# A change to a kernel

A Trainium2 kernel in Tile for eight cores. Each change is traced through the code before it is run; then its result is given, and at the end why.

## The inputs

From the reference program:

~~~python
D_MODEL = 1024
BATCH = 1
SEQ = 256
DEPTH = 2
D_MIX = D_MODEL
GLA_WIDTH = D_MODEL // 4
N_GLA_HEADS = 4
GLA_DV = GLA_WIDTH // N_GLA_HEADS
GLA_DK = GLA_DV // 2
GLA_Q = N_GLA_HEADS * GLA_DK
GLA_V = N_GLA_HEADS * GLA_DV
GLA_RANK = 16
GATE_TEMP = 16.0
GLA_CHUNK = 64
DIFF_WIDTH = D_MODEL // 2
DIFF_DQK = 64
N_DIFF_HEADS = DIFF_WIDTH // (2 * DIFF_DQK)
DIFF_DV = 2 * DIFF_DQK
DIFF_QK = N_DIFF_HEADS * 2 * DIFF_DQK
DIFF_V = N_DIFF_HEADS * DIFF_DV
Q_BLOCK = 128
NUM_BUCKETS = 32
MAX_DISTANCE = 128
CONV_CH = D_MODEL // 4
CONV_K = 31
D_FF = 2816
PLE_DIM = 256
NORM_EPS = 1e-6
IN_SPLIT_SIZES = (GLA_Q, GLA_Q, GLA_V, GLA_V, GLA_RANK, GLA_RANK,
                  DIFF_QK, DIFF_QK, DIFF_V, CONV_CH, CONV_CH)
D_IN = GLA_Q * 2 + GLA_V * 2 + GLA_RANK * 2 + DIFF_QK * 2 + DIFF_V + CONV_CH * 2
kernel_name = "hybrid_gla_diffattn_conformer_encoder"
~~~

The reference program's inputs, by name, type and shape, before any split over the cores:

~~~text
x: bfloat16 [1, 256, 1024]
p: bfloat16 [2, 1, 256, 256]
ffn1_norm: bfloat16 [2, 1024]
ffn1_w_gate: bfloat16 [2, 1024, 2816]
ffn1_w_up: bfloat16 [2, 1024, 2816]
ffn1_w_down: bfloat16 [2, 2816, 1024]
mix_norm: bfloat16 [2, 1024]
w_in: bfloat16 [2, 1024, 2848]
w_out: bfloat16 [2, 1024, 1024]
gla_gk_up_f: bfloat16 [2, 16, 128]
gla_gk_bias_f: bfloat16 [2, 128]
gla_gk_up_b: bfloat16 [2, 16, 128]
gla_gk_bias_b: bfloat16 [2, 128]
gla_out_norm: bfloat16 [2, 64]
diff_q_norm: bfloat16 [2, 64]
diff_k_norm: bfloat16 [2, 64]
diff_lambda: bfloat16 [2, 4, 64]
diff_out_norm: bfloat16 [2, 128]
rel_bias: bfloat16 [32, 4, 2]
conv_dw_w: bfloat16 [2, 31, 256]
conv_dw_b: bfloat16 [2, 256]
conv_norm_g: bfloat16 [2, 256]
conv_norm_b: bfloat16 [2, 256]
ffn2_norm: bfloat16 [2, 1024]
ffn2_w_gate: bfloat16 [2, 1024, 2816]
ffn2_w_up: bfloat16 [2, 1024, 2816]
ffn2_w_down: bfloat16 [2, 2816, 1024]
ple_norm: bfloat16 [2, 1024]
ple_w_gate: bfloat16 [2, 1024, 1024]
ple_w_proj: bfloat16 [2, 256, 1024]
~~~

## The kernel

This version passes the check below. Parts that the changes do not touch are left out, as marked.

~~~python
import math
import numpy as np
import ml_dtypes
import concourse.bass as bass
from concourse import mybir
BF = mybir.dt.bfloat16
F32 = mybir.dt.float32
A = mybir.AluOpType
F = mybir.ActivationFunctionType
AX = mybir.AxisListType
MESH = ("core_a", "core_b", "hbm")
HEAD = ("core_a", "core_b")
G8 = [list(range(8))]
EPS = 1e-6
def input_shard_spec():
    return {
        "x": (None, MESH, None),
        "p": (None, None, MESH, None),
        "ffn1_w_gate": (None, None, MESH),
        "ffn1_w_up": (None, None, MESH),
        "ffn1_w_down": (None, MESH, None),
        "ffn2_w_gate": (None, None, MESH),
# ... lines 23 to 30 left out
def _bucket(rel):
    n = np.abs(rel)
    q = np.log(np.maximum(n, 1).astype(np.float32) / np.float32(8)) / np.float32(math.log(16.0))
    large = 8 + (q.astype(np.float32) * np.float32(8)).astype(np.int32)
    large = np.minimum(large, 15)
    return (rel > 0).astype(np.int32) * 16 + np.where(n < 8, n, large)
def _bf(a):
    return np.ascontiguousarray(np.asarray(a, np.float32).astype(ml_dtypes.bfloat16))
def _constants():
    eye = np.eye(128)
    blk = np.kron(np.eye(2), np.ones((64, 64))) / 64
    rep = np.zeros((128, 128))
    for r in range(32):
        rep[r, r::32] = 1
    mats = np.concatenate(
        [eye, np.full((128, 128), 1 / 1024), np.full((128, 128), 1 / 128), blk, np.full((128, 128), 1 / 256), rep,
         eye - 1 / 256, np.full((128, 128), -1 / 256)], 1)
    oneh = np.zeros((32, 512))
    for i in range(511):
        oneh[_bucket(np.array(255 - i)), i] = 1
    tok = np.arange(256)
    dirs = np.zeros((4, 128, 528))
    part = np.arange(128)
    for i in range(4):
        d, odd = i % 2, i // 2
        for pr in range(2):
            j = 128 * pr + part
            dirs[i, :, 256 * pr:256 * pr + 256] = tok[None, :] >= j[:, None] if d == 0 else tok[None, :] <= j[:, None]
        sg = 1.0 - 2.0 * d
        dirs[i, part, 512 + part // 32 + d] = -sg / 16
        dirs[i, :, 517] = sg / 16
        dirs[i, :, 518] = (part % 32) // 16 == d
        dirs[i, d, 519] = 1
        dirs[i, :, 520 + odd] = 1
        dirs[i, :, 522] = -sg / 16
    return _bf(mats), _bf(oneh), _bf(dirs)
def kernel(tc, ins, outs):
    nc = tc.nc
    pid = nc.partition_id()
    head = pid // 2
    par = pid % 2
    c_mats, c_oneh, c_dirs = _constants()
    d_mats = nc.inline_tensor(c_mats, name="c_mats")
    d_oneh = nc.inline_tensor(c_oneh, name="c_oneh")
    d_dirs = nc.inline_tensor(c_dirs, name="c_dirs")
    d_bias = nc.dram_tensor("bias_scr", [2, 512], BF, kind="Internal")
    import contextlib
    with contextlib.ExitStack() as st:
        cp = st.enter_context(tc.sbuf_pool(name="cp", bufs=1))
        wf = st.enter_context(tc.sbuf_pool(name="wf", bufs=2))
        wm = st.enter_context(tc.sbuf_pool(name="wm", bufs=1))
        ap = st.enter_context(tc.sbuf_pool(name="ap", bufs=2))
        mp = st.enter_context(tc.sbuf_pool(name="mp", bufs=1))
        xp = st.enter_context(tc.sbuf_pool(name="xp", bufs=2))
        pw = st.enter_context(tc.psum_pool(name="pw", bufs=7))
        pj = st.enter_context(tc.psum_pool(name="pj", bufs=1))
        st.enter_context(tc.manual_schedule())
        _body(tc, nc, ins, outs, pid, head, par, cp, wf, wm, ap, mp, xp, pw, pj, d_mats, d_oneh, d_dirs, d_bias)
def _body(tc, nc, ins, outs, pid, head, par, cp, wf, wm, ap, mp, xp, pw, pj, d_mats, d_oneh, d_dirs, d_bias):
    V, S, T, P = nc.vector, nc.scalar, nc.tensor, nc.gpsimd
    mm = T.matmul
    def psum(name):
        return pw.tile([128, 512], F32, name=name, tag="ps")
    def raw(i):
        return i.ins if hasattr(i, "ins") else i
    def after(dma, inst):
        if inst is not None:
            tc.add_manual_dep(raw(dma), raw(inst).name,
                              mybir.DependencyInfo(mybir.DependencyClass.Sync, mybir.DependencyReason.DATA), reason="load slot")
    mats = cp.tile([128, 1024], BF, name="mats")
    xin = cp.tile([32, 1024], BF, name="xin")
    grow = cp.tile([48, 128], BF, name="grow")
    grow0 = cp.tile([16, 128], BF, name="grow0")
    gains = cp.tile([128, 4, 2, 8], BF, name="gains")
    relb = cp.tile([32, 2], BF, name="relb")
    oneh = cp.tile([32, 512], BF, name="oneh")
    nc.sync.dma_start(out=xin[:], in_=ins["x"][0, :, :])
    nc.sync.dma_start(out=mats[:, 0:256], in_=d_mats[:, 0:256])
    S.dma_start(out=grow0[:], in_=ins["ffn1_norm"].rearrange("l (b p) -> (l b) p", b=8))
    ident, o1024, o128, blk64, o256, rep, cen, ncen = (mats[:, 128 * i:128 * i + 128] for i in range(8))
    eps = cp.tile([128, 1], F32, name="eps")
    V.memset(eps[:], EPS)
    weights = {}
    def stage_ffn(l, which):
        wg = wf.tile([128, 8, 352], BF, name="wg", tag="wg")
        wu = wf.tile([128, 8, 352], BF, name="wu", tag="wu")
        wd = wf.tile([128, 3, 1024], BF, name="wd", tag="wd")
        weights[which, l] = (wg, wu, wd)
        def gu(t, k):
            src = ins[f"{which}_w_{k}"][l].rearrange("(b p) f -> p b f", b=8)
            return lambda g, eng=nc.sync: after(eng.dma_start(out=t[:], in_=src), g)
        def down(g, eng=nc.sync):
            src = ins[f"{which}_w_down"][l]
            after(eng.dma_start(out=wd[:, 0:2, :], in_=src[0:256, :].rearrange("(t p) f -> p t f", p=128)), g)
            after(eng.dma_start(out=wd[0:96, 2, :], in_=src[256:352, :]), g)
        return dict(g=gu(wg, "gate"), u=gu(wu, "up"), d=down)
    def stage_mix(l):
        w = ins["w_in"][l].rearrange("(b p) f -> p b f", b=8)
        wo = ins["w_out"][l]
        t = dict(
            gq=wm.tile([128, 8, 32], BF, name="w_gq"), gk=wm.tile([128, 8, 32], BF, name="w_gk"),
            low=wm.tile([128, 8, 32], BF, name="w_low"), go=wm.tile([128, 8, 256], BF, name="w_go"),
            dq=wm.tile([128, 8, 128], BF, name="w_dq"), dk=wm.tile([128, 8, 128], BF, name="w_dk"),
            v=wm.tile([128, 8, 192], BF, name="w_v"), cv=wm.tile([128, 8, 512], BF, name="w_cv"),
            od=wm.tile([128, 4, 1024], BF, name="w_od", tag="w_od"), og=wm.tile([128, 2, 1024], BF, name="w_og"),
            oc=wm.tile([128, 2, 1024], BF, name="w_oc"), gqr=wm.tile([128, 8, 4, 32], BF, name="w_gqr"))
        weights["mix", l] = t
        def ld(dst, src):
            return lambda g: after(nc.sync.dma_start(out=dst, in_=src), g)
        return dict(
            go=ld(t["go"][:], w[:, :, 512:768]),
            low=ld(t["low"][:], w[:, :, 768:800]),
            gq=ld(t["gq"][:], w[:, :, bass.ds(head * 32, 32)]),
            gk=ld(t["gk"][:], w[:, :, bass.ds(head * 32 + 128, 32)]),
            dk=ld(t["dk"][:], w[:, :, bass.ds(head * 128 + 1312, 128)]),
            dq=ld(t["dq"][:], w[:, :, bass.ds(head * 128 + 800, 128)]),
            v0=ld(t["v"][:, :, 0:64], w[:, :, bass.ds(head * 64 + 256, 64)]),
            v1=ld(t["v"][:, :, 64:192], w[:, :, bass.ds(head * 128 + 1824, 128)]),
            ca=ld(t["cv"][:, :, 0:256], w[:, :, 2336:2592]),
            cg=ld(t["cv"][:, :, 256:512], w[:, :, 2592:2848]),
            oc=ld(t["oc"][:], wo[768:1024, :].rearrange("(t p) f -> p t f", p=128)),
            od=ld(t["od"][:], wo[256:768, :].rearrange("(t p) f -> p t f", p=128)),
            og=ld(t["og"][:], wo[0:256, :].rearrange("(t p) f -> p t f", p=128)))
    def stage_ple(l):
        g = wm.tile([128, 8, 1024], BF, name="w_pg", tag="w_pg")
        q = wm.tile([128, 2, 1024], BF, name="w_pp")
        weights["ple", l] = (g, q)
        src = ins["ple_w_gate"][l].rearrange("(b p) f -> p b f", b=8)
        def piece(i):
            return lambda s: after(nc.sync.dma_start(out=g[:, 2 * i:2 * i + 2, :], in_=src[:, 2 * i:2 * i + 2, :]), s)
        out = {f"g{i}": piece(i) for i in range(4)}
        out["q"] = lambda s: after(nc.sync.dma_start(out=q[:], in_=ins["ple_w_proj"][l].rearrange("(b p) f -> p b f", b=2)), s)
        return out
    def run(st, keys, g=None):
        for k in keys.split():
            st[k](g)
    f1 = [None, None]
# ... lines 168 to 176 left out
    cw = cp.tile([68, 256], BF, name="cw")
    nrows = cp.tile([8, 128], BF, name="nrows")
    dirs = cp.tile([128, 528], BF, name="dirs")
    upr = cp.tile([32, 2, 32], BF, name="upr")
    brow = cp.tile([2, 2, 32], BF, name="brow")
    lamt = cp.tile([128, 2, 4, 64], BF, name="lamt")
    pin = cp.tile([32, 2, 256], BF, name="pin")
    tab = cp.tile([2, 512], BF, name="tab")
# ... lines 185 to 194 left out
    def mixer_params():
        d(out=mats[:, 256:1024], in_=d_mats[:, 256:1024])
        d(out=dirs[:], in_=d_dirs[bass.ds(pid % 4, 1), :, :].rearrange("o p f -> (o p) f"))
        d(out=upr[0:16, :, :], in_=ins["gla_gk_up_f"].rearrange("l r d -> r l d"))
        d(out=upr[16:32, :, :], in_=ins["gla_gk_up_b"].rearrange("l r d -> r l d"))
        d(out=brow[0:1, :, :], in_=ins["gla_gk_bias_f"][:, :].unsqueeze(0))
        d(out=brow[1:2, :, :], in_=ins["gla_gk_bias_b"][:, :].unsqueeze(0))
    def late_params():
        d(out=lamt[:], in_=ins["diff_lambda"][:, :, :].partition_broadcast(128))
        d(out=pin[:], in_=ins["p"][:, 0, :, :].rearrange("l t f -> t l f"))
    class Group:
        def __init__(self, outs):
            self.cm = tc.collective(replica_groups=G8, shared_outs=outs, sems=len(outs))
            self.cc = self.cm.__enter__()
            self.i = 0
        def close(self):
            self.cm.__exit__(None, None, None)
        def send(self, dst, src, **kw):
            sem = self.cc.sems[self.i]
            self.i += 1
            inc = self.cc.remote_dma_broadcast_einops(dst, src, remote_sem=sem, **kw)
            self.cc.wait_inc(sem, inc, acquire=[dst])
        def gather(self, dst, src):
            self.send(dst, src, repeat="R p f -> S p R f")
        def alltoall(self, dst, src):
            self.send(dst, src, rearrange="R p S f -> S p R f")
    scratch = pj.tile([128, 512], F32, name="scratch")
    junk = cp.tile([128, 512], BF, name="junk")
    V.memset(junk[:], 0.5)
    def warm(n):
        for _ in range(n):
            mm(scratch[:], junk[:, 0:128], junk[:], start=True, stop=True)
    def rstd_of(ss_ps, n, name, parts=128):
        ln = ap.tile([128, n], F32, name=name + "_ln")
        rs = ap.tile([128, n], F32, name=name + "_rs")
        S.activation(ln[0:parts, :], ss_ps, F.Ln, bias=eps[0:parts, :])
        S.activation(rs[0:parts, :], ln[0:parts, :], F.Exp, scale=-0.5)
        return rs
    def norm_front(x, gi, l, xg):
        sq = ap.tile([128, 8, 16], BF, name="n_sq")
        S.activation(sq[:], x[:], F.Square)
        V.tensor_tensor(out=xg[:], in0=x[:], in1=gains[:, gi, l, :].unsqueeze(2).to_broadcast([128, 8, 16]), op=A.mult)
        def rstd():
            ps = psum("n_ps")
            for b in range(8):
                mm(ps[:, 0:16], o1024, sq[:, b, :], start=b == 0, stop=b == 7)
            return rstd_of(ps[:, 0:16], 16, "n")
        return rstd
    def norm(x, gi, l, h_out):
        xg = ap.tile([128, 8, 16], F32, name="n_xg")
        rs = norm_front(x, gi, l, xg)()
        return V.tensor_tensor(out=h_out, in0=xg[:], in1=rs[:].unsqueeze(1).to_broadcast([128, 8, 16]), op=A.mult)
    def sigmoid(e, g):
        S.activation(e, g, F.Exp, scale=-1.0)
        S.activation(e, e, F.Ln, bias=1.0)
        S.activation(e, e, F.Exp, scale=-1.0)
    hT = cp.tile([128, 10, 8, 32], BF, name="hT")
    V.memset(hT[:, 0, :, :], 0.0)
# ... lines 253 to 255 left out
    class Ffn:
        def __init__(self, l, which, gi):
            self.l, self.gi = l, gi
            self.wg, self.wu, self.wd = weights[which, l]
            self.hF = [xp.tile([128, 8, 8, 16], BF, name=f"hF{s}") for s in range(2)]
            self.r = [xp.tile([128, 8, 128], BF, name=f"r{s}") for s in range(2)]
            self.acts = [None, None]
            self.silu = [None, None]
        def bufs(self):
            return [self.hF[0][:], self.hF[1][:], self.r[0][:], self.r[1][:]]
        def N(self, s, x, cc):
            h = ap.tile([128, 8, 16], BF, name=f"h{s}")
            i = norm(x, self.gi, self.l, h[:])
            cc.gather(self.hF[s][:].rearrange("p r b t -> p r (b t)"), h[:].rearrange("p b t -> p (b t)"))
            return i
        spans = ((0, 256, 128), (256, 352, 96))
        def project(self, w, ps, s, i, on_start=nothing):
            lo, hi, n = self.spans[i]
            for j in range(lo, hi, n):
                for b in range(8):
                    k = mm(ps[0:n, j - lo:j - lo + 128], w[:, b, j:j + n], self.hF[s][:, :, b, :], start=b == 0, stop=b == 7)
                    if j == 0 and b == 0:
                        on_start(k)
        def gate(self, s, on_start=nothing):
            gc, e = [], []
            for i in range(2):
# ... lines 282 to 284 left out
                gc.append(ap.tile([128, c], F32, name=f"f_gc{i}"))
                e.append(ap.tile([128, c], F32, name=f"f_e{i}"))
                V.tensor_scalar(out=gc[i][0:n, :], in0=ps[0:n, 0:c], scalar1=-43.0, scalar2=None, op0=A.max)
            for src, fn, kw in ((gc, F.Exp, dict(scale=-1.0)), (e, F.Ln, dict(bias=1.0)), (e, F.Exp, dict(scale=-1.0))):
                for i in range(2):
                    n = self.spans[i][2]
# ... lines 291 to 295 left out
        def up(self, s, on_start=nothing):
# ... lines 297 to 301 left out
            for i in range(2):
                n, c = self.spans[i][2], 256 >> i
                a = ap.tile([128, c], BF, name=f"f_a{i}")
# ... lines 305 to 308 left out
        def D(self, s, cc):
            y = xp.tile([128, 8, 8, 16], BF, name=f"y{s}")
            dn = [psum("f_pd") for _ in range(2)]
            for t, (a, n) in enumerate(self.acts[s]):
                for b in range(8):
                    mm(dn[b // 4][:, 128 * (b % 4):128 * (b % 4) + 128], self.wd[0:n, t, 128 * b:128 * b + 128], a,
                       start=t == 0 and b % 4 == 0, stop=t == 2, skip_group_check=True)
                    if t == 2 and b % 4 == 3:
                        dst = y[:, :, b - 3:b + 1, :].rearrange("p s b t -> p b s t")
                        src = dn[b // 4][:].rearrange("p (b s t) -> p b s t", b=4, s=8)
                        if b == 7:
                            last = S.copy(out=dst, in_=src)
                        else:
                            V.tensor_copy(out=dst, in_=src)
            cc.alltoall(self.r[s][:], y[:].rearrange("p s b t -> p s (b t)"))
            return last
        def U(self, s, x, on_sum=nothing):
            ps = psum("f_sum")
            for k in range(8):
                i = mm(ps[:, 0:128], ident, self.r[s][:, k, :], start=k == 0, stop=k == 7)
                if k == 0:
                    on_sum(i)
            xn = ap.tile([128, 8, 16], F32, name=f"x{s}")
            V.scalar_tensor_tensor(out=xn[:].rearrange("p b t -> p (b t)"), in0=ps[:, 0:128], scalar=0.5,
                                   in1=x[:].rearrange("p b t -> p (b t)"), op0=A.mult, op1=A.add)
            return xn
    ones2 = cp.tile([2, 256], BF, name="ones2")
    KZ = cp.tile([128, 4, 64], BF, name="KZ")
    ysend = cp.tile([128, 8, 48], BF, name="ysend")
    V.memset(ones2[:], 1.0)
    V.memset(KZ[:], 0.0)
    C = cp.tile([128, 257], F32, name="C")
    V.memset(C[:, 0:1], 0.0)
    V.memset(ysend[:], 0.0)
    warm(3)
    xh = [ap.tile([128, 8, 16], F32, name=f"x{s}") for s in range(2)]
    xps = pw.tile([128, 8, 32], BF, name="xps", tag="ps")
    for b in range(8):
        T.transpose(xps[:, b, :], xin[:, 128 * b:128 * b + 128], ident[0:32, 0:32])
    for s in range(2):
        V.tensor_copy(out=xh[s][:], in_=xps[:, :, 16 * s:16 * s + 16])
    gps = pw.tile([128, 16], BF, name="gps", tag="ps")
    T.transpose(gps[:], grow0[:], ident[0:16, 0:16])
    V.tensor_copy(out=gains[:, 0].rearrange("p l b -> p (l b)"), in_=gps[:])
    cwT = cp.tile([128, 2, 68], BF, name="cwT")
    cpar = cp.tile([128, 2, 6], F32, name="cpar")
    sg = cp.tile([128, 6], F32, name="sg")
    pT = cp.tile([128, 2, 2, 32], BF, name="pT")
    up = cp.tile([128, 2, 4, 32], BF, name="up")
    bias2 = cp.tile([2, 2, 4, 32], BF, name="bias2")
    bias = cp.tile([128, 2, 256], BF, name="bias")
    nlam = cp.tile([128, 2], F32, name="nlam")
    nT = cp.tile([128, 8], F32, name="nT")
    def setup_gains():
        ps = pw.tile([128, 48], BF, name="gps2", tag="ps")
        T.transpose(ps[:], grow[:], ident[0:48, 0:48])
        V.tensor_copy(out=gains[:, 1:4].rearrange("p i l b -> p (i l b)"), in_=ps[:])
    def setup_taps():
        ps = pw.tile([128, 2, 68], BF, name="cwps", tag="ps")
        for k in range(2):
            T.transpose(ps[:, k, :], cw[:, 128 * k:128 * k + 128], ident[0:68, 0:68])
        V.tensor_copy(out=cwT[:], in_=ps[:])
        V.tensor_copy(out=cpar[:], in_=ps[:, :, 62:68])
    def setup_bias():
        ps = psum("bps")
        mm(ps[0:2, 0:512], relb[:], oneh[:], start=True, stop=True)
        V.tensor_copy(out=tab[:], in_=ps[0:2, 0:512])
        d(out=d_bias[:, :], in_=tab[:])
    def setup_bias_read():
        for m in range(2):
            d(out=bias[:, m, :],
              in_=bass.AP(tensor=d_bias[:, :].tensor, offset=512 * m, ap=[[32, 8], [1, 16], [1, 256 + 16]])[:, :, bass.ds(par * 16, 256)])
    def setup_rest():
        V.tensor_copy(out=sg[:], in_=dirs[:, 517:523])
        ps = pw.tile([128, 8], BF, name="nps", tag="ps")
        T.transpose(ps[:], nrows[:], ident[0:8, 0:8])
        V.tensor_copy(out=nT[:], in_=ps[:])
        V.tensor_scalar(out=nT[:, 0:2], in0=nT[:, 0:2], scalar1=0.125, scalar2=None, op0=A.mult)
        for l in range(2):
            li = 0.8 - 0.6 * math.exp(-0.3 * l)
            V.tensor_scalar(out=nT[:, 6 + l:7 + l], in0=nT[:, 6 + l:7 + l], scalar1=1.0 - li, scalar2=None, op0=A.mult)
        ups = psum("ups")
        mm(ups[:, 0:64], rep[0:32, :], upr[:].rearrange("r l d -> r (l d)"), start=True, stop=True)
        for l in range(2):
            V.tensor_scalar(out=up[:, l, :, :], in0=ups[:, 32 * l:32 * l + 32].unsqueeze(1).to_broadcast([128, 4, 32]),
                            scalar1=sg[:, 1:2], scalar2=None, op0=A.mult)
            V.tensor_scalar(out=bias2[:, l, :, :], in0=brow[:, l, :].unsqueeze(1).to_broadcast([2, 4, 32]),
                            scalar1=sg[0:2, 2:3], scalar2=None, op0=A.mult)
    def setup_pT():
        pps = pw.tile([128, 2, 2, 32], BF, name="pps", tag="ps")
        for l in range(2):
            for kb in range(2):
                T.transpose(pps[:, l, kb, :], pin[:, l, 128 * kb:128 * kb + 128], ident[0:32, 0:32])
        V.tensor_copy(out=pT[:], in_=pps[:])
    def setup_lambda():
        lpr = cp.tile([128, 4, 64], F32, name="lpr")
        lsm = cp.tile([128, 4], F32, name="lsm")
        lv = lamt[:].rearrange("p l (a b) d -> p (l a) b d", b=2)
        V.tensor_tensor(out=lpr[:], in0=lv[:, :, 0, :], in1=lv[:, :, 1, :], op=A.mult)
        V.tensor_reduce(out=lsm[:], in_=lpr[:], axis=AX.X, op=A.add)
        S.activation(lsm[:], lsm[:], F.Exp)
        for l in range(2):
            li = 0.8 - 0.6 * math.exp(-0.3 * l)
            V.scalar_tensor_tensor(out=nlam[:, l:l + 1], in0=lsm[:, 2 * l + 1:2 * l + 2], scalar=-li, in1=lsm[:, 2 * l:2 * l + 1],
                                   op0=A.add, op1=A.subtract)
    class Diag:
        def __init__(self, l):
            self.l = l
            self.todo = [(k, t) for k in range(2) for t in range(0, 31, 2)]
            self.dg = wm.tile([128, 2, 31, 128], BF, name="diag")
        def build(self, n, eng=None):
            for _ in range(n):
                if self.todo:
                    k, t = self.todo.pop(0 if eng is None else -1)
                    m = min(2, 31 - t)
                    (eng or V).tensor_tensor(
                        out=self.dg[:, k, t:t + m, :], in0=ident.unsqueeze(1).to_broadcast([128, m, 128]),
                        in1=cwT[:, k, 31 * self.l + t:31 * self.l + t + m].unsqueeze(2).to_broadcast([128, m, 128]), op=A.mult)
    diag = [None, None]
    def mixer_norm(x, l, s, h):
        norm(x, 1, l, h[:, :, 16 * s:16 * s + 16])
    def mixer(x, h, l, on_wait=nothing, on_start=nothing, on_sent=nothing):
        w = weights["mix", l]
        dg = diag[l].dg
        yr = mp.tile([128, 8, 48], BF, name="yr")
# ... lines 434 to 436 left out
        z = zps[:, 0:256]
        mm(z, bias2[:, l, :, :].rearrange("p m d -> p (m d)"), ones2[:], start=True, stop=False)
        sc = [psum(f"m_s{m}") for m in range(2)]
        for m in range(2):
            mm(sc[m][:, 0:256], ident, bias[:, m, ::-1], start=True, stop=False)
        warm(6)
        on_wait()
        dps = psum("m_qk")
        for b in range(8):
            i = mm(dps[:, 256:384], w["dq"][:, b, :], hS[:, :, b, bass.ds(par * 16, 16)], start=b == 0, stop=b == 7)
            if b == 0:
                on_start(i)
        for b in range(8):
            mm(dps[:, 0:256], w["dk"][:, b, :], hS[:, :, b, :], start=b == 0, stop=b == 7)
        lps = psum("m_low")
        for i in range(2):
            for j in range(4):
                b = 2 * j + i
                mm(lps[32 * j:32 * j + 32, 0:256], w["low"][:, b, :], hS[:, :, b, :], start=i == 0, stop=i == 1,
                   tile_position=(0, 32 * j))
        sq = mp.tile([128, 384], BF, name="m_sq")
        S.activation(sq[:], dps[:, 0:384], F.Square)
        lowT = mp.tile([128, 256], BF, name="lowT")
        V.tensor_copy(out=lowT[:], in_=lps[:, 0:256])
        cps = [psum("m_cg"), psum("m_ca")]
        def conv_in(i):
            for b in range(8):
                mm(cps[1 - i // 2][:, 96 * (i % 2):96 * (i % 2) + 96], w["cv"][:, b, 128 * i:128 * i + 128], hT[:, bass.ds(pid, 3), b, :],
                   start=b == 0, stop=b == 7)
        conv_in(2)
        mm(z, up[:, l, :, :].rearrange("p m d -> p (m d)"), lowT[:], start=False, stop=True)
        sps = lps
        mm(sps[:, 0:384], blk64, sq[:], start=True, stop=True)
        conv_in(3)
        az = mp.tile([128, 256], F32, name="az")
        mz = mp.tile([128, 256], F32, name="mz")
        S.activation(az[:], z, F.Abs)
        V.tensor_scalar(out=mz[:], in0=z, scalar1=0.0, scalar2=None, op0=A.min)
        ln = mp.tile([128, 384], F32, name="m_ln")
        rs = mp.tile([128, 384], F32, name="m_rs")
        S.activation(ln[:], sps[:, 0:384], F.Ln, bias=eps[:])
        S.activation(az[:], az[:], F.Exp, scale=-1.0)
        S.activation(rs[:], ln[:], F.Exp, scale=-0.5)
        S.activation(az[:], az[:], F.Ln, bias=1.0)
        ce = mp.tile([128, 192], F32, name="c_e")
        kn = mp.tile([128, 256], BF, name="kn")
        qn = mp.tile([128, 128], BF, name="qn")
        V.scalar_tensor_tensor(out=qn[:], in0=dps[:, 256:384], scalar=nT[:, l:l + 1], in1=rs[:, 256:384], op0=A.mult, op1=A.mult)
        V.scalar_tensor_tensor(out=kn[:], in0=dps[:, 0:256], scalar=nT[:, 2 + l:3 + l], in1=rs[:, 0:256], op0=A.mult, op1=A.mult)
        V.tensor_tensor_scan(out=C[:, 1:257], data0=mz[:], data1=az[:], initial=0.0, op0=A.add, op1=A.subtract)
        c5 = mp.tile([128, 5], F32, name="c5")
        c0 = mp.tile([128, 1], F32, name="c0")
        V.scalar_tensor_tensor(out=c5[:], in0=C[:, 0:257:64], scalar=1.0, in1=dirs[:, 512:517], op0=A.mult, op1=A.mult, accum_out=c0[:])
        EQ = mp.tile([128, 256], F32, name="EQ")
        S.activation(EQ[:], C[:, bass.ds((pid + 1) % 2, 256)], F.Exp, scale=sg[:, 0:1], bias=c0[:])
        V.tensor_scalar(out=ce[:], in0=cps[0][:, 0:192], scalar1=-43.0, scalar2=None, op0=A.max)
        nc0 = mp.tile([128, 1], F32, name="nc0")
        V.tensor_scalar(out=nc0[:], in0=c0[:], scalar1=-1.0, scalar2=None, op0=A.mult)
        WK = mp.tile([128, 256], F32, name="WK")
        S.activation(WK[:], C[:, bass.ds((pid + 1) % 2, 256)], F.Exp, scale=sg[:, 5:6], bias=nc0[:])
        conv_in(0)
        conv_in(1)
        qps = psum("m_q")
        for b in range(8):
            mm(qps[:, 0:256], w["gqr"][:, b, :, :].rearrange("p m d -> p (m d)"), hS[:, :, b, :], start=b == 0, stop=b == 7)
        for m in range(2):
            g = slice(64 * m, 64 * m + 64)
            mm(sc[m][:, 0:256], qn[g, :], kn[g, :], start=False, stop=True)
        for b in range(8):
            for m in range(4):
                mm(qps[32 * m:32 * m + 32, 256:320], w["gk"][:, b, :], hS[:, 2 * m:2 * m + 2, b, :], start=b == 0, stop=b == 7,
                   tile_position=(0, 32 * m))
        vps = psum("m_v")
        def values(k):
            for b in range(8):
                for j in range(4):
                    mm(vps[32 * j:32 * j + 32, 192 * k:192 * k + 192], hS[:, 4 * k + j, b, :], w["v"][:, b, :],
                       start=b == 0, stop=b == 7, tile_position=(0, 32 * j))
        values(0)
        kps = psum("m_k")
        u = mp.tile([128, 2, 96], BF, name="u")
        def conv_taps(k):
            for t in range(31):
                mm(kps[:, 32 * k:32 * k + 32], dg[:, k, t, :], u[:, k, 17 + t:49 + t], start=t == 0, stop=t == 30)
        pr = mp.tile([128, 2, 256], BF, name="pr")
        nmx = mp.tile([128, 2], F32, name="nmx")
        den = mp.tile([128, 2], F32, name="den")
        dsm = mp.tile([128, 2, 128], BF, name="dsm")
        Q = mp.tile([128, 256], BF, name="Q")
        for m in range(2):
            V.tensor_reduce(out=nmx[:, m:m + 1], in_=sc[m][:, 0:256], axis=AX.X, op=A.max, negate=True)
            S.activation(pr[:, m, :], sc[m][:, 0:256], F.Exp, bias=nmx[:, m:m + 1], accum_out=den[:, m:m + 1])
        for m in range(4):
            g = slice(32 * m, 32 * m + 32)
            V.scalar_tensor_tensor(out=KZ[g, m, :], in0=qps[g, 256:320], scalar=32.0 ** -0.5, in1=WK[g, 64 * m:64 * m + 64],
                                   op0=A.mult, op1=A.mult)
        V.scalar_tensor_tensor(out=Q[:], in0=EQ[:], scalar=1.0, in1=qps[:, 0:256], op0=A.min, op1=A.mult)
        sigmoid(ce[:], ce[:])
        V.tensor_tensor(out=u[:].rearrange("p k t -> p (k t)"), in0=cps[1][:, 0:192], in1=ce[:], op=A.mult)
        values(1)
        vsb = mp.tile([128, 2, 192], BF, name="vsb")
        S.copy(out=vsb[:], in_=vps[:, 0:384].rearrange("p (k f) -> p k f", k=2))
        conv_taps(0)
        aps = [psum("m_A0"), psum("m_A1")]
        for k in range(2):
            mm(aps[k][:, 0:256], KZ[:, 2 * k:2 * k + 2, :].rearrange("p m c -> p (m c)"), Q[:], start=True, stop=True)
        V.reciprocal(den[:], den[:])
        V.tensor_scalar(out=dsm[:, 0, :], in0=ident, scalar1=den[:, 0:1], scalar2=None, op0=A.mult)
        V.tensor_scalar(out=dsm[:, 1, :], in0=ident, scalar1=den[:, 1:2], scalar2=nlam[:, l:l + 1], op0=A.mult, op1=A.mult)
        tps = psum("m_t")
        for k in range(2):
            for m in range(2):
                mm(tps[:, 128 * k:128 * k + 128], pr[:, m, 128 * k:128 * k + 128], dsm[:, m, :], start=m == 0, stop=m == 1)
        wT = mp.tile([128, 256], BF, name="wT")
        S.copy(out=wT[:], in_=tps[:, 0:256])
        ops = psum("m_o")
        At = mp.tile([128, 2, 256], BF, name="At")
        for k in range(2):
            V.tensor_tensor(out=At[:, k, :], in0=aps[k][:, 0:256], in1=dirs[:, 256 * k:256 * k + 256], op=A.mult)
            mm(ops[0:64, 0:256], vsb[:, k, 0:64], At[:, k, :], start=k == 0, stop=k == 1)
        ods = psum("m_od")
        for k in range(2):
            mm(ods[:, 0:128], vsb[:, k, 64:192], wT[:, 128 * k:128 * k + 128], start=k == 0, stop=k == 1)
        V.tensor_scalar(out=ysend[64:128, :, 16:48], in0=ops[0:64, 0:256].rearrange("p (s t) -> p s t", s=8),
                        scalar1=sg[0:64, 4:5], scalar2=None, op0=A.mult)
        S.activation(ysend[0:64, :, 16:48], ops[0:64, 0:256].rearrange("p (s t) -> p s t", s=8), F.Copy, scale=sg[0:64, 3:4])
        i = V.tensor_copy(out=ysend[:, :, 0:16], in_=ods[:, 0:128].rearrange("p (s t) -> p s t", s=8))
        on_sent(i)
        conv_taps(1)
        cc.alltoall(yr[:], ysend[:])
        cc.close()
        c = mp.tile([128, 2, 32], BF, name="c")
        lnps = psum("m_ln")
        xq = mp.tile([128, 64], BF, name="xq")
        V.tensor_tensor(out=c[:], in0=kps[:, 0:64].rearrange("p (k t) -> p k t", k=2),
                        in1=cpar[:, :, l].unsqueeze(2).to_broadcast([128, 2, 32]), op=A.add)
        gops = psum("m_go")
        for e in range(2):
            for b in range(8):
                mm(gops[:, 32 * e:32 * e + 32], w["go"][:, b, 128 * e:128 * e + 128], h[:, b, :], start=b == 0, stop=b == 7)
        for k in range(2):
            for k2 in range(2):
                mm(lnps[:, 32 * k:32 * k + 32], cen if k == k2 else ncen, c[:, k2, :], start=k2 == 0, stop=k2 == 1)
        S.activation(xq[:], lnps[:, 0:64], F.Square)
        for k in range(2):
            mm(lnps[:, 64:96], o256, xq[:, 32 * k:32 * k + 32], start=k == 0, stop=k == 1)
        gc = mp.tile([128, 2, 32], F32, name="go_c")
        gs = mp.tile([128, 2, 32], F32, name="go_s")
        yc0 = mp.tile([128, 2, 32], F32, name="yc0")
        ys = mp.tile([128, 2, 32], F32, name="y_s")
        V.tensor_scalar(out=gc[:], in0=gops[:, 0:64].rearrange("p (j t) -> p j t", j=2), scalar1=-43.0, scalar2=None, op0=A.max)
        S.activation(gs[:], gc[:], F.Exp, scale=-1.0)
        crs = rstd_of(lnps[:, 64:96], 32, "c")
        odq = mp.tile([128, 8, 16], BF, name="odq")
        S.activation(odq[:], yr[:, :, 0:16], F.Square)
        og = mp.tile([128, 2, 32], F32, name="og")
        V.tensor_reduce(out=og[:], in_=yr[:, :, 16:48].rearrange("p (j s) t -> p j t s", s=4), axis=AX.X, op=A.add)
        ogq = mp.tile([128, 2, 32], BF, name="ogq")
        V.tensor_tensor(out=ogq[:], in0=og[:], in1=og[:], op=A.mult)
        fps = psum("m_f")
        mm(fps[:, 0:128], o128, odq[:].rearrange("p r t -> p (r t)"), start=True, stop=True)
        mm(fps[:, 128:192], blk64, ogq[:].rearrange("p j t -> p (j t)"), start=True, stop=True)
        S.activation(gs[:], gs[:], F.Ln, bias=1.0)
        S.activation(gs[:], gs[:], F.Exp, scale=-1.0)
        for k in range(2):
            V.scalar_tensor_tensor(out=yc0[:, k, :], in0=lnps[:, 32 * k:32 * k + 32], scalar=cpar[:, k, 2 + l:3 + l], in1=crs[:], op0=A.mult, op1=A.mult)
        for k in range(2):
            V.tensor_scalar(out=yc0[:, k, :], in0=yc0[:, k, :], scalar1=cpar[:, k, 4 + l:5 + l], scalar2=-43.0, op0=A.add, op1=A.max)
        dr = rstd_of(fps[:, 0:192], 192, "d")
        sigmoid(ys[:], yc0[:])
        V.scalar_tensor_tensor(out=gs[:], in0=gc[:], scalar=nT[:, 4 + l:5 + l], in1=gs[:], op0=A.mult, op1=A.mult)
        V.tensor_tensor(out=og[:], in0=og[:], in1=gs[:], op=A.mult)
        yd = mp.tile([128, 4, 32], BF, name="yd")
        V.scalar_tensor_tensor(out=yd[:].rearrange("p e (d t) -> p (e d) t", d=2), in0=yr[:, :, 0:16], scalar=nT[:, 6 + l:7 + l],
                               in1=dr[:, 0:128].rearrange("p (r t) -> p r t", t=16), op0=A.mult, op1=A.mult)
        yg = mp.tile([128, 2, 32], BF, name="yg")
        V.tensor_tensor(out=yg[:].rearrange("p j t -> p (j t)"), in0=og[:].rearrange("p j t -> p (j t)"), in1=dr[:, 128:192], op=A.mult)
        yc = mp.tile([128, 2, 32], BF, name="yc")
        V.tensor_tensor(out=yc[:], in0=yc0[:], in1=ys[:], op=A.mult)
        wps = psum("m_w")
        parts = [("od", yd, e) for e in range(4)] + [("og", yg, e) for e in range(2)] + [("oc", yc, e) for e in range(2)]
        for i, (k, y, e) in enumerate(parts):
            for b in range(8):
                mm(wps[:, 32 * b:32 * b + 32], w[k][:, e, 128 * b:128 * b + 128], y[:, e, :], start=i == 0 and b == 0, stop=i == 7,
                   skip_group_check=True)
        xn = []
        for s in range(2):
            xn.append(ap.tile([128, 8, 16], F32, name=f"x{s}"))
            V.tensor_tensor(out=xn[s][:], in0=wps[:, 0:256].rearrange("p (b t) -> p b t", b=8)[:, :, 16 * s:16 * s + 16], in1=x[s][:], op=A.add)
        return xn
    def ple_proj(l):
        wp = weights["ple", l][1]
        pps = psum("p_p")
        for b in range(8):
            for k in range(2):
                mm(pps[:, 32 * b:32 * b + 32], wp[:, k, 128 * b:128 * b + 128], pT[:, l, k, :], start=k == 0, stop=k == 1)
        pv = mp.tile([128, 8, 32], F32, name="pv")
        S.copy(out=pv[:], in_=pps[:, 0:256].rearrange("p (b t) -> p b t", b=8))
        return pv
    def emit(s):
        tp = psum("o_t")
        for k in range(2):
            mm(tp[0:64, 128 * k:128 * k + 128], xb[s][:, k].rearrange("p j t -> p (j t)"), ident, start=True, stop=True)
        xo = mp.tile([64, 256], BF, name=f"xo{s}")
        V.tensor_copy(out=xo[:], in_=tp[0:64, 0:256])
        cc.gather(ot[:, s], xo[:])
        res = outs[0][0].rearrange("(r t) f -> t r f", t=32)[16 * s:16 * s + 16]
        for j in range(4):
            (nc.sync, S)[j % 2].dma_start(out=res[:, :, 256 * j:256 * j + 256], in_=ot[16 * j:16 * j + 16, s])
    class Ple:
        def __init__(self, l, s, x, pv):
            self.l, self.s, self.x, self.pv = l, s, x, pv
            self.xg = ap.tile([128, 8, 16], BF, name="p_xg")
            self.stats = norm_front(x, 3, l, self.xg)
        def gate(self, bs, on_start=nothing):
            self.ps = psum("p_g")
            wg = weights["ple", self.l][0]
            for b in bs:
                for k in range(8):
                    i = mm(self.ps[:, 16 * b:16 * b + 16], wg[:, k, 128 * b:128 * b + 128], self.xg[:, k, :], start=k == 0, stop=k == 7)
                    if b == 0 and k == 0:
                        on_start(i)
        def finish(self, out=None):
            gc = ap.tile([128, 8, 16], F32, name="p_gc")
            V.tensor_tensor(out=gc[:], in0=self.ps[:, 0:128].rearrange("p (b t) -> p b t", b=8),
                            in1=self.rs[:].unsqueeze(1).to_broadcast([128, 8, 16]), op=A.mult)
            g = ap.tile([128, 8, 16], F32, name="p_e")
            V.tensor_scalar(out=gc[:], in0=gc[:], scalar1=-43.0, scalar2=None, op0=A.max)
            sigmoid(g[:], gc[:])
            V.tensor_tensor(out=g[:], in0=self.pv[:, :, 16 * self.s:16 * self.s + 16], in1=g[:], op=A.mult)
            if out is None:
                xn = ap.tile([128, 8, 16], F32, name=f"x{self.s}")
# ... lines 669 to 672 left out
            V.tensor_tensor(out=out, in0=self.x[:].rearrange("p (j k) t -> p j k t", k=2),
                            in1=g[:].rearrange("p (j k) t -> p j k t", k=2), op=A.add)
            return xn
    def replicate_gq(l):
        w = weights["mix", l]
        P.tensor_copy(out=w["gqr"][:], in_=w["gq"][:].unsqueeze(2).to_broadcast([128, 8, 4, 32]))
    def first_ffn(l, ff, cc, x, on_gate, on_up, on_gate_b, on_up_b, on_down, mid=nothing, half=nothing, late=nothing):
# ... lines 680 to 695 left out
        h = ap.tile([128, 8, 32], BF, name="h_mix")
# ... lines 697 to 713 left out
    def half0():
        setup_gains()
        setup_bias()
        late_params()
        setup_bias_read()
    def down0(i):
        run(mx[0], "cg ca", i)
    def late0():
        setup_rest()
    x, h = first_ffn(0, ff, cc, xh, nothing, nothing, nothing, nothing, down0, mid=setup_taps, half=half0, late=late0)
    for l in range(2):
        f2[l] = stage_ffn(l, "ffn2")
        pl[l] = stage_ple(l)
        def start_mix(i, l=l):
            run(mx[l], "v0 v1 od go og oc", i)
        def sent_mix(i, l=l):
            run(f2[l], "g u", i)
        def wait_mix(l=l):
            if l == 0:
                setup_lambda()
            diag[l].build(32)
# ... lines 735 to 741 left out
        else:
            xb = [mp.tile([128, 2, 4, 16], BF, name=f"xb{s}") for s in range(2)]
            ot = wm.tile([128, 4, 1024], BF, name="ot", tag="w_od")[0:64, :, :].rearrange("p (s a) (c f) -> p s (a c) f", s=2, f=256)
# ... lines 745 to 756 left out
        def start_up(i):
            run(pl[l], "g3", i)
            if l == 0:
                run(f1[1], "g", i)
# ... lines 761 to 778 left out
        if l == 0:
# ... lines 780 to 782 left out
            x, h = first_ffn(1, nx, cc, [xa, xc], nothing, lambda i: run(mx[1], "low dq", i), lambda i: run(mx[1], "dk gq gk", i), nothing,
                             lambda i: run(mx[1], "cg ca", i), mid=lambda: nx.N(1, xc, cc))
    emit(1)
    cc.close()
~~~

## The check

Each version is built for the chip and then run in the instruction-level simulator with its race detector on. The run must end, and the outputs must be finite and agree with the reference within bounds. A version can fail by a data race, a semaphore race, a deadlock, NaN or inf, wrong values, a read of memory that it has not written, or a refusal by the build. The simulator fills memory that was never written with NaN and refuses most reads of bytes that still belong to an earlier tile. Tile gives a tile its slot at its first write; tiles of one tag take their slots in the order in which the code first writes them, while other ready work may be reordered; a deadlock over slots is found when the kernel is built.

## Change 1, to the kernel above

~~~diff
--- before.py
+++ after.py
@@ -56,13 +56,11 @@
         for pr in range(2):
             j = 128 * pr + part
             dirs[i, :, 256 * pr:256 * pr + 256] = tok[None, :] >= j[:, None] if d == 0 else tok[None, :] <= j[:, None]
-        sg = 1.0 - 2.0 * d
-        dirs[i, part, 512 + part // 32 + d] = -sg / 16
-        dirs[i, :, 517] = sg / 16
-        dirs[i, :, 518] = (part % 32) // 16 == d
-        dirs[i, d, 519] = 1
-        dirs[i, :, 520 + odd] = 1
-        dirs[i, :, 522] = -sg / 16
+        dirs[i, part, 512 + 2 * (part // 32 + d) + d] = -1 / 16
+        dirs[i, :, 522] = 1
+        dirs[i, :, 523] = (part % 32) // 16 == d
+        dirs[i, d, 524] = 1
+        dirs[i, :, 525 + odd] = 1
     return _bf(mats), _bf(oneh), _bf(dirs)
 def kernel(tc, ins, outs):
     nc = tc.nc
@@ -337,8 +335,8 @@
     ysend = cp.tile([128, 8, 48], BF, name="ysend")
     V.memset(ones2[:], 1.0)
     V.memset(KZ[:], 0.0)
-    C = cp.tile([128, 257], F32, name="C")
-    V.memset(C[:, 0:1], 0.0)
+    C = cp.tile([128, 320], F32, name="C")
+    V.memset(C[:], 0.0)
     V.memset(ysend[:], 0.0)
     warm(3)
     xh = [ap.tile([128, 8, 16], F32, name=f"x{s}") for s in range(2)]
@@ -352,7 +350,7 @@
     V.tensor_copy(out=gains[:, 0].rearrange("p l b -> p (l b)"), in_=gps[:])
     cwT = cp.tile([128, 2, 68], BF, name="cwT")
     cpar = cp.tile([128, 2, 6], F32, name="cpar")
-    sg = cp.tile([128, 6], F32, name="sg")
+    sg = cp.tile([128, 5], F32, name="sg")
     pT = cp.tile([128, 2, 2, 32], BF, name="pT")
     up = cp.tile([128, 2, 4, 32], BF, name="up")
     bias2 = cp.tile([2, 2, 4, 32], BF, name="bias2")
@@ -379,7 +377,7 @@
             d(out=bias[:, m, :],
               in_=bass.AP(tensor=d_bias[:, :].tensor, offset=512 * m, ap=[[32, 8], [1, 16], [1, 256 + 16]])[:, :, bass.ds(par * 16, 256)])
     def setup_rest():
-        V.tensor_copy(out=sg[:], in_=dirs[:, 517:523])
+        V.tensor_copy(out=sg[:], in_=dirs[:, 522:527])
         ps = pw.tile([128, 8], BF, name="nps", tag="ps")
         T.transpose(ps[:], nrows[:], ident[0:8, 0:8])
         V.tensor_copy(out=nT[:], in_=ps[:])
@@ -472,36 +470,40 @@
         mz = mp.tile([128, 256], F32, name="mz")
         S.activation(az[:], z, F.Abs)
         V.tensor_scalar(out=mz[:], in0=z, scalar1=0.0, scalar2=None, op0=A.min)
+        ce = mp.tile([128, 192], F32, name="c_e")
+        V.tensor_scalar(out=ce[:], in0=cps[0][:, 0:192], scalar1=-43.0, scalar2=None, op0=A.max)
         ln = mp.tile([128, 384], F32, name="m_ln")
         rs = mp.tile([128, 384], F32, name="m_rs")
+        S.activation(az[:], az[:], F.Exp, scale=-1.0)
         S.activation(ln[:], sps[:, 0:384], F.Ln, bias=eps[:])
-        S.activation(az[:], az[:], F.Exp, scale=-1.0)
+        S.activation(az[:], az[:], F.Ln, bias=1.0)
         S.activation(rs[:], ln[:], F.Exp, scale=-0.5)
-        S.activation(az[:], az[:], F.Ln, bias=1.0)
-        ce = mp.tile([128, 192], F32, name="c_e")
+        S.activation(ce[:], ce[:], F.Exp, scale=-1.0)
+        S.activation(ce[:], ce[:], F.Ln, bias=1.0)
         kn = mp.tile([128, 256], BF, name="kn")
         qn = mp.tile([128, 128], BF, name="qn")
+        V.tensor_tensor_scan(out=C[:, bass.ds(1 + pid % 2, 256)], data0=mz[:], data1=az[:], initial=0.0, op0=A.add, op1=A.subtract)
+        c5 = mp.tile([128, 5, 2], F32, name="c5")
+        c0 = mp.tile([128, 1], F32, name="c0")
+        nc0 = mp.tile([128, 1], F32, name="nc0")
+        V.scalar_tensor_tensor(out=c5[:], in0=C[:].rearrange("p (a c) -> p a c", a=5)[:, :, 0:2], scalar=1.0,
+                               in1=dirs[:, 512:522].rearrange("p (a c) -> p a c", a=5), op0=A.mult, op1=A.mult, accum_out=c0[:])
+        V.tensor_scalar(out=nc0[:], in0=c0[:], scalar1=-1.0, scalar2=None, op0=A.mult)
+        EW = mp.tile([128, 2, 256], F32, name="EW")
+        S.activation(EW[:, 0, :], C[:, 1:257], F.Exp, scale=1.0 / 16, bias=c0[:])
+        S.activation(ce[:], ce[:], F.Exp, scale=-1.0)
+        S.activation(EW[:, 1, :], C[:, 1:257], F.Exp, scale=-1.0 / 16, bias=nc0[:])
+        EQ = EW[:, bass.ds(pid % 2, 1), :].rearrange("p o t -> p (o t)")
+        WK = EW[:, bass.ds((pid + 1) % 2, 1), :].rearrange("p o t -> p (o t)")
+        ca = mp.tile([128, 192], F32, name="c_a")
+        S.copy(out=ca[:], in_=cps[1][:, 0:192])
         V.scalar_tensor_tensor(out=qn[:], in0=dps[:, 256:384], scalar=nT[:, l:l + 1], in1=rs[:, 256:384], op0=A.mult, op1=A.mult)
         V.scalar_tensor_tensor(out=kn[:], in0=dps[:, 0:256], scalar=nT[:, 2 + l:3 + l], in1=rs[:, 0:256], op0=A.mult, op1=A.mult)
-        V.tensor_tensor_scan(out=C[:, 1:257], data0=mz[:], data1=az[:], initial=0.0, op0=A.add, op1=A.subtract)
-        c5 = mp.tile([128, 5], F32, name="c5")
-        c0 = mp.tile([128, 1], F32, name="c0")
-        V.scalar_tensor_tensor(out=c5[:], in0=C[:, 0:257:64], scalar=1.0, in1=dirs[:, 512:517], op0=A.mult, op1=A.mult, accum_out=c0[:])
-        EQ = mp.tile([128, 256], F32, name="EQ")
-        S.activation(EQ[:], C[:, bass.ds((pid + 1) % 2, 256)], F.Exp, scale=sg[:, 0:1], bias=c0[:])
-        V.tensor_scalar(out=ce[:], in0=cps[0][:, 0:192], scalar1=-43.0, scalar2=None, op0=A.max)
-        nc0 = mp.tile([128, 1], F32, name="nc0")
-        V.tensor_scalar(out=nc0[:], in0=c0[:], scalar1=-1.0, scalar2=None, op0=A.mult)
-        WK = mp.tile([128, 256], F32, name="WK")
-        S.activation(WK[:], C[:, bass.ds((pid + 1) % 2, 256)], F.Exp, scale=sg[:, 5:6], bias=nc0[:])
         conv_in(0)
         conv_in(1)
         qps = psum("m_q")
         for b in range(8):
             mm(qps[:, 0:256], w["gqr"][:, b, :, :].rearrange("p m d -> p (m d)"), hS[:, :, b, :], start=b == 0, stop=b == 7)
-        for m in range(2):
-            g = slice(64 * m, 64 * m + 64)
-            mm(sc[m][:, 0:256], qn[g, :], kn[g, :], start=False, stop=True)
         for b in range(8):
             for m in range(4):
                 mm(qps[32 * m:32 * m + 32, 256:320], w["gk"][:, b, :], hS[:, 2 * m:2 * m + 2, b, :], start=b == 0, stop=b == 7,
@@ -513,30 +515,35 @@
                     mm(vps[32 * j:32 * j + 32, 192 * k:192 * k + 192], hS[:, 4 * k + j, b, :], w["v"][:, b, :],
                        start=b == 0, stop=b == 7, tile_position=(0, 32 * j))
         values(0)
+        for m in range(2):
+            g = slice(64 * m, 64 * m + 64)
+            mm(sc[m][:, 0:256], qn[g, :], kn[g, :], start=False, stop=True)
+        values(1)
         kps = psum("m_k")
         u = mp.tile([128, 2, 96], BF, name="u")
-        def conv_taps(k):
-            for t in range(31):
+        def conv_taps(k, lo, hi):
+            for t in range(lo, hi):
                 mm(kps[:, 32 * k:32 * k + 32], dg[:, k, t, :], u[:, k, 17 + t:49 + t], start=t == 0, stop=t == 30)
+        P.tensor_tensor(out=u[:].rearrange("p k t -> p (k t)"), in0=ca[:], in1=ce[:], op=A.mult)
         pr = mp.tile([128, 2, 256], BF, name="pr")
         nmx = mp.tile([128, 2], F32, name="nmx")
         den = mp.tile([128, 2], F32, name="den")
         dsm = mp.tile([128, 2, 128], BF, name="dsm")
         Q = mp.tile([128, 256], BF, name="Q")
+        def keys(ms):
+            for m in ms:
+                g = slice(32 * m, 32 * m + 32)
+                V.scalar_tensor_tensor(out=KZ[g, m, :], in0=qps[g, 256:320], scalar=32.0 ** -0.5, in1=WK[g, 64 * m:64 * m + 64],
+                                       op0=A.mult, op1=A.mult)
+        keys((0, 1))
         for m in range(2):
             V.tensor_reduce(out=nmx[:, m:m + 1], in_=sc[m][:, 0:256], axis=AX.X, op=A.max, negate=True)
             S.activation(pr[:, m, :], sc[m][:, 0:256], F.Exp, bias=nmx[:, m:m + 1], accum_out=den[:, m:m + 1])
-        for m in range(4):
-            g = slice(32 * m, 32 * m + 32)
-            V.scalar_tensor_tensor(out=KZ[g, m, :], in0=qps[g, 256:320], scalar=32.0 ** -0.5, in1=WK[g, 64 * m:64 * m + 64],
-                                   op0=A.mult, op1=A.mult)
-        V.scalar_tensor_tensor(out=Q[:], in0=EQ[:], scalar=1.0, in1=qps[:, 0:256], op0=A.min, op1=A.mult)
-        sigmoid(ce[:], ce[:])
-        V.tensor_tensor(out=u[:].rearrange("p k t -> p (k t)"), in0=cps[1][:, 0:192], in1=ce[:], op=A.mult)
-        values(1)
+        keys((2, 3))
+        V.scalar_tensor_tensor(out=Q[:], in0=EQ, scalar=1.0, in1=qps[:, 0:256], op0=A.min, op1=A.mult)
         vsb = mp.tile([128, 2, 192], BF, name="vsb")
         S.copy(out=vsb[:], in_=vps[:, 0:384].rearrange("p (k f) -> p k f", k=2))
-        conv_taps(0)
+        conv_taps(0, 0, 24)
         aps = [psum("m_A0"), psum("m_A1")]
         for k in range(2):
             mm(aps[k][:, 0:256], KZ[:, 2 * k:2 * k + 2, :].rearrange("p m c -> p (m c)"), Q[:], start=True, stop=True)
@@ -547,6 +554,7 @@
         for k in range(2):
             for m in range(2):
                 mm(tps[:, 128 * k:128 * k + 128], pr[:, m, 128 * k:128 * k + 128], dsm[:, m, :], start=m == 0, stop=m == 1)
+        conv_taps(0, 24, 31)
         wT = mp.tile([128, 256], BF, name="wT")
         S.copy(out=wT[:], in_=tps[:, 0:256])
         ops = psum("m_o")
@@ -562,7 +570,7 @@
         S.activation(ysend[0:64, :, 16:48], ops[0:64, 0:256].rearrange("p (s t) -> p s t", s=8), F.Copy, scale=sg[0:64, 3:4])
         i = V.tensor_copy(out=ysend[:, :, 0:16], in_=ods[:, 0:128].rearrange("p (s t) -> p s t", s=8))
         on_sent(i)
-        conv_taps(1)
+        conv_taps(1, 0, 31)
         cc.alltoall(yr[:], ysend[:])
         cc.close()
         c = mp.tile([128, 2, 32], BF, name="c")
@@ -586,9 +594,9 @@
         ys = mp.tile([128, 2, 32], F32, name="y_s")
         V.tensor_scalar(out=gc[:], in0=gops[:, 0:64].rearrange("p (j t) -> p j t", j=2), scalar1=-43.0, scalar2=None, op0=A.max)
         S.activation(gs[:], gc[:], F.Exp, scale=-1.0)
-        crs = rstd_of(lnps[:, 64:96], 32, "c")
         odq = mp.tile([128, 8, 16], BF, name="odq")
         S.activation(odq[:], yr[:, :, 0:16], F.Square)
+        crs = rstd_of(lnps[:, 64:96], 32, "c")
         og = mp.tile([128, 2, 32], F32, name="og")
         V.tensor_reduce(out=og[:], in_=yr[:, :, 16:48].rearrange("p (j s) t -> p j t s", s=4), axis=AX.X, op=A.add)
         ogq = mp.tile([128, 2, 32], BF, name="ogq")
@@ -596,13 +604,16 @@
         fps = psum("m_f")
         mm(fps[:, 0:128], o128, odq[:].rearrange("p r t -> p (r t)"), start=True, stop=True)
         mm(fps[:, 128:192], blk64, ogq[:].rearrange("p j t -> p (j t)"), start=True, stop=True)
+        for k in range(2):
+            V.scalar_tensor_tensor(out=yc0[:, k, :], in0=lnps[:, 32 * k:32 * k + 32], scalar=cpar[:, k, 2 + l:3 + l], in1=crs[:], op0=A.mult, op1=A.mult)
+        for k in range(2):
+            V.tensor_scalar(out=yc0[:, k, :], in0=yc0[:, k, :], scalar1=cpar[:, k, 4 + l:5 + l], scalar2=-43.0, op0=A.add, op1=A.max)
+        dl = mp.tile([128, 192], F32, name="d_ln")
+        dr = mp.tile([128, 192], F32, name="d_rs")
         S.activation(gs[:], gs[:], F.Ln, bias=1.0)
+        S.activation(dl[:], fps[:, 0:192], F.Ln, bias=eps[:])
         S.activation(gs[:], gs[:], F.Exp, scale=-1.0)
-        for k in range(2):
-            V.scalar_tensor_tensor(out=yc0[:, k, :], in0=lnps[:, 32 * k:32 * k + 32], scalar=cpar[:, k, 2 + l:3 + l], in1=crs[:], op0=A.mult, op1=A.mult)
-        for k in range(2):
-            V.tensor_scalar(out=yc0[:, k, :], in0=yc0[:, k, :], scalar1=cpar[:, k, 4 + l:5 + l], scalar2=-43.0, op0=A.add, op1=A.max)
-        dr = rstd_of(fps[:, 0:192], 192, "d")
+        S.activation(dr[:], dl[:], F.Exp, scale=-0.5)
         sigmoid(ys[:], yc0[:])
         V.scalar_tensor_tensor(out=gs[:], in0=gc[:], scalar=nT[:, 4 + l:5 + l], in1=gs[:], op0=A.mult, op1=A.mult)
         V.tensor_tensor(out=og[:], in0=og[:], in1=gs[:], op=A.mult)
~~~

### Trace

1. The hunks in order.
 - `_constants`: `dirs` columns 512 to 526 are laid out anew.
 - `C` grows from 257 to 320 F32 columns, all set to zero; `sg` shrinks to 5 columns, copied from `dirs[:, 522:527]`.
 - Mixer gate part: `ce` starts earlier, the scan output has a run-time offset, `c5` becomes [128, 5, 2], `EQ`/`WK` become run-time slices of a new `EW` [128, 2, 256], and a new `ca` [128, 192] is copied from `cps[1]`.
 - Score matmuls and `values(1)` are moved; `conv_taps` takes a range; `u` is made on GpSimd; `keys` is split in two.
 - `conv_taps(0, ...)` is split 24 + 7; `conv_taps(1, 0, 31)`.
 - Tail: `crs` after `odq`, `yc0` lines earlier, `dl`/`dr` written out in `mp`.

2. Constants. Is any column misplaced? The new write is `512 + 2 * (part // 32 + d) + d`. For part 0, d 0 it is 512; for part 127, d 1 it is 512 + 8 + 1 = 521. Columns 522 to 526 hold 1, the rank mask, the row selector and the two parity columns. `sg[:, 1:2]`, `sg[0:2, 2:3]`, `sg[0:64, 3:4]` and `4:5` therefore get the same meanings as before. The width 528 covers 526, and -1/16 is exact in bf16. No fault.

3. Gate algebra. Let c[k] be the old prefix sum with c[0] = 0. The scan now writes `C[:, bass.ds(1 + pid % 2, 256)]`, that is columns 1..256 for d = 0 and 2..257 for d = 1.
 - Reading `C[:, 1:257]` gives c[t+1] for d = 0 and c[t] for d = 1, which is what the old `bass.ds((pid + 1) % 2, 256)` gave.
 - The view "p (a c)" with a = 5 has 64 columns per row. The coefficient at a = m + d, c = d selects C[64m] for d = 0 and C[64(m+1) + 1] = c[64(m+1)] for d = 1. The highest column is 257, which the scan writes for d = 1 and the memset for d = 0.
 - `EW[:, 0]` is exp((C + 16·c0)/16) and `EW[:, 1]` its inverse. The old sign for d = 1 was reversed, so EQ is index 1 there and WK index 0. `bass.ds(pid % 2, 1)` and `bass.ds((pid + 1) % 2, 1)` give that.
 - In layer 1 column 1 of d = 1 cores is still zero, since each core always writes at one offset.
 The algebra agrees.

4. `ce` order: `V.tensor_scalar(out=ce[:], in0=cps[0][:, 0:192]...)` follows `conv_in(2)` and `conv_in(3)`, which use `cps[1 - i // 2]` with i // 2 = 1, hence `cps[0]`. Then Exp, Ln with bias 1.0, Exp: the sigmoid. Written before read.

5. `ca`. Who writes `cps[1][:, 0:192]` before `S.copy(out=ca[:], in_=cps[1][:, 0:192])`? `conv_in(i)` writes `cps[1 - i // 2][:, 96 * (i % 2):...]`: i = 0 gives `cps[1]` columns 0..95, i = 1 gives `cps[1]` columns 96..191, and i = 2, 3 give `cps[0]`. The calls printed before the copy are `conv_in(2)` and `conv_in(3)` only. After the copy come the `qn` and `kn` lines, and then the unchanged `conv_in(0)` and `conv_in(1)`. So both writers stand after the reader in the code.
 - In the old code the reader of `cps[1]` was the `V.tensor_tensor` for `u`, far below `conv_in(1)`. That dependency was read after write; the new copy turns it into a write after a read.
 - Could reordering rescue it? Dependencies follow the code order of accesses, so the matmuls are ordered behind the copy, if anything. No schedule puts the data there first.
 - Could a previous write count? `cps` is made anew in each `mixer` call by `psum("m_ca")`, and the tile has had no write at all when the copy reads it. A slot is given at the first write, which is `conv_in(0)`. Whatever bank the read lands on holds nothing of this tile: never-written bytes or an earlier tile's, on every core in layer 0.

6. Does the value go further? `P.tensor_tensor(out=u..., in0=ca[:], in1=ce[:])` feeds the taps, so the convolution branch would be spoilt even if the read were let through. GpSimd operands are otherwise legal: `ca`, `ce` and `u` are all SBUF, and the Trainium skill's PSUM page bars GpSimd only from PSUM.

7. PSUM slots. Live before `m_q`: zps, two `m_s`, `m_qk`, `m_low`, `m_cg`, `m_ca`, seven of `bufs=7`. `m_q` needs zps free, whose last readers are the Abs and min steps. `m_v` and `m_k` follow the releases of `m_cg` (after the max for `ce`) and `m_low` (after the Ln of `sps`). None of these readers waits on `m_q`. No cycle among the printed lines.

8. Split taps. `conv_taps(0, 0, 24)` starts at t = 0 and `conv_taps(0, 24, 31)` stops at t = 30; the matmuls between them go to `m_A0`, `m_A1` and `m_t`, other tiles and hence other banks. By the Trainium skill's PSUM page a start clears bits of its own bank only, so the sum continues. `conv_taps(1, 0, 31)` starts in the same bank as columns 0..31 once those are complete; only bits are cleared, not data.

9. Moved scores and keys. `qn` and `kn` are written above the moved score matmuls; `keys((0, 1))` reads `qps[g, 256:320]`, complete before `values(0)`, and `WK`. `KZ` rows 64..127 are filled by `keys((2, 3))` before the `aps` matmuls. `values(1)` precedes `vsb`. All written first.

10. Tail. `crs` is still before both `yc0` loops, which are before `sigmoid(ys[:], yc0[:])`. `dl` reads `fps` after its two matmuls, with `eps`. `dr` is 192 wide as its readers expect. In order.

11. Space: `ca` adds 768 bytes, `C` 252, `dl` and `dr` 1536 in `mp`, against 3072 released in `ap`. Small; no sum needed.

12. Weighing. One fault stands, on every schedule and core: the copy of `cps[1]` ahead of the only matmuls that write it. It should show as a read of PSUM that this tile has not written. A builder refusal of a read on a tile without a slot is the alternative; wrong values or NaN would come only after the read itself. The forecast is a failure by an unwritten read.

Verdict before the run: it reads memory that it has not written, or goes out of bounds (chance of passing: 3 in 100).

### Result

The version read memory that it had not written, or went out of bounds.

~~~text
concourse.bass_interp.WorkerFailure: Worker process crashed during simulation: 1 (exit code 1), 2 (exit code 1), 3 (exit code 1), 4 (exit code 1), 5 (exit code 1), 6 (exit code 1), 7 (exit code 1), 8 (exit code 1)
Worker 1 raised RuntimeError: Attempt to read data for psum tensor m_ca_682 (id: 33) accessed memory that's potentially conflicting with
- f_pg_395 (line 91, id: 12)
- n_ps_589 (line 91, 
~~~

## Trying a fix

Step 5 found this fault: `m_ca_682` is `cps[1]`, whose bytes still belong to `f_pg_395` and `n_ps_589` when `S.copy` reads them; the message is cut after the latter. The copy must follow `conv_in(0)` and `conv_in(1)`, and moving it leaves the matmul order unchanged.

~~~diff
--- before.py
+++ after.py
@@ -497,9 +497,9 @@
         WK = EW[:, bass.ds((pid + 1) % 2, 1), :].rearrange("p o t -> p (o t)")
         ca = mp.tile([128, 192], F32, name="c_a")
-        S.copy(out=ca[:], in_=cps[1][:, 0:192])
         V.scalar_tensor_tensor(out=qn[:], in0=dps[:, 256:384], scalar=nT[:, l:l + 1], in1=rs[:, 256:384], op0=A.mult, op1=A.mult)
         V.scalar_tensor_tensor(out=kn[:], in0=dps[:, 0:256], scalar=nT[:, 2 + l:3 + l], in1=rs[:, 0:256], op0=A.mult, op1=A.mult)
         conv_in(0)
         conv_in(1)
+        S.copy(out=ca[:], in_=cps[1][:, 0:192])
         qps = psum("m_q")
         for b in range(8):
~~~

The two calls write columns 0..191 of `cps[1]`, and the copy then reads exactly those, still before `u` needs `ca`. ScalarE waits for matmuls that need nothing issued after the copy, so no slot cycle among the seven banks appears. No tile is added. What remains is what the early crash hid, among it the values from the run-time offset of the scan output and from the accumulator over the three-dimensional `c5`, the run-time offsets of `EW`, and `u` on GpSimd. Their arithmetic holds on the page, so passing is likely. Chance of passing: 86 in 100.

The patched version passed the check.

The run confirms the cause: with the copy below `conv_in(1)` the check passes, though the patched version was not run on a chip. The patch cures the fault, since `ca` now takes the matmuls' values, and adds no order beyond that read. ScalarE's instruction order stays as the change had it, so no part of the change is given up. The other hunks passed together; no run tested one of them alone.

## Why change 1 failed

The rule that decides comes from the stated check: most reads of bytes that still belong to an earlier tile are refused, and this copy on ScalarE is one of them. Before the change, the first reader of `cps[1]` was the `V.tensor_tensor` for `u`, which stood below `conv_in(1)` and so protected these lines. A chip would be harmed too: by the code, `ca` would take whatever the bank held and carry it through `u` into the convolution taps (not run).

The trace in hindsight. Step 5 decided it. Step 12 left open a builder refusal as the alternative; the result settles that the build went through and the simulator's workers refused the read. The pass of the patched version fits steps 3, 7 and 8, which cleared the gate algebra, the slots and the split taps.

Step 9 holds: the ranges of `keys((2, 3))`, 32m to 32m+31 for m = 2 and 3, recount to `KZ` rows 64..127. The recount of step 3 (highest `C` column 257), step 7 (seven slots) and step 11 (768, 252, 1536, 3072 bytes) agrees.

To carry over. When a change copies a PSUM tile out earlier than its old reader stood, run the index expression of the writer, here `cps[1 - i // 2]`, for each call above the new read, and check that those calls fill that tile and not its neighbour.
